# A change to a kernel

A Trainium2 kernel in raw Bass. Each change is traced through the code before it is run; then its result is given, and at the end why.

## The inputs

From the reference program:

~~~python
D_MODEL = 1024
BATCH = 1
SEQ = 256
DEPTH = 1
HEAD_DIM = 64
DIL_GROUPS = ((128, 1), (512, 4), (2048, 16))
A_HEADS_PER_GROUP = 4
A_HEADS = A_HEADS_PER_GROUP * len(DIL_GROUPS)
A_OUT = A_HEADS_PER_GROUP * HEAD_DIM
B_HEADS = 4
B_V_DIM = 2 * HEAD_DIM
B_OUT = B_HEADS * B_V_DIM
C_HEADS = 4
C_OUT = C_HEADS * HEAD_DIM
IDX_HEADS = 8
IDX_DIM = 64
TOPK_MAX = 256
D_FF = 2816
NUM_BUCKETS = 32
MAX_DISTANCE = 2048
BIAS_HEADS = A_HEADS + B_HEADS + C_HEADS
Q_BLOCK = 128
RMS_EPS = 1e-6
A_QKV_COLS = 3 * A_HEADS * HEAD_DIM
B_QK_COLS = 4 * B_HEADS * HEAD_DIM
B_V_COLS = B_HEADS * B_V_DIM
C_COLS = C_HEADS * HEAD_DIM + 2 * HEAD_DIM
IDX_COLS = IDX_HEADS * IDX_DIM + IDX_DIM + IDX_HEADS
GATE_COLS = 3 * D_MODEL
N_IN = A_QKV_COLS + B_QK_COLS + B_V_COLS + C_COLS + IDX_COLS + GATE_COLS
DEPTH_2 = 2
MEM_LEN = 256
MLA_HEADS = 8
MLA_NOPE = 64
MLA_ROPE = 32
MLA_V = 64
MLA_Q_RANK = 384
MLA_KV_RANK = 256
ROPE_BASE = 10000.0
NSA_HEADS = 8
NSA_KV_HEADS = 2
NSA_DH = 64
def setup_inputs(seed=0):
    out = dict(first_inputs(seed))
    for name, value in second_inputs(seed + 1).items():
        if name != "x":
            out[name + "_2"] = value
    return out
def setup_inputs(seed=0):
    import zlib
    import numpy as np
    out = dict(_drawn_inputs(seed))
    spreads = {}
    factors = {'diff_lambda': 6.145,
     'ffn2_norm': 3.001,
     'ln_in_g_2': 2.715,
     'ln_mem_g_2': 8.0,
     'ln_mem_b_2': 5.563,
     'mla_cq_g_2': 8.0,
     'mla_ckv_g_2': 8.0,
     'nsa_pe_k_2': 8.0,
     'nsa_w1_k_2': 3.304,
     'nsa_b1_k_2': 8.0,
     'nsa_w2_k_2': 3.446,
     'nsa_pe_v_2': 8.0,
     'nsa_b1_v_2': 8.0,
     'ffn_conv_b_2': 6.474}
    for name, (base, spread) in spreads.items():
        noise = np.random.default_rng([zlib.crc32(name.encode()), seed]).standard_normal(out[name].shape)
        drawn = base * np.exp(spread * noise) if base else spread * noise
        out[name] = __import__('jax').numpy.asarray(drawn.astype(out[name].dtype))
    for name, factor in factors.items():
        out[name] = (out[name] * factor).astype(out[name].dtype)
    return out
~~~

## The kernel

This version passes the check below. Parts that the changes do not touch are left out, as marked.

~~~python
import math
from contextlib import ExitStack
import numpy as np
import concourse.bass as bass
from concourse import mybir
F32 = mybir.dt.float32
ALU = mybir.AluOpType
ACT = mybir.ActivationFunctionType
AX = mybir.AxisListType
P = 128
T = 256
TT = T // P
D = 1024
KD = D // P
# ... lines 15 to 21 left out
BUCKETS = 32
BIAS_HEADS = 20
GROUPS = ((128, 1), (512, 4), (2048, 16))
NSEL = 64
LAYERS = 2
ALPHA = (2.0 * LAYERS) ** 0.25
# ... lines 28 to 36 left out
N_LIN = 1976
NC = 15
# ... lines 39 to 45 stand in the diff
V_CW, V_CG = 22640, 22896
V_XQT, V_XKT, V_XV = 0, 2048, 4096
RING = 4
SLOT = 4096
DOWN = (4, 4, 4, 4, 4, 2)
UPS, DOWNS = 11, len(DOWN)
FIRST_PANELS = [2] * UPS + [1] * DOWNS + [1] * 16 + [1] * 3 + [1] * 2 + [2] * UPS + [1] * DOWNS
LAYER_PANELS = [1] * 4 + [1] * 2 + [2] * 2 + [1] * 2 + [1] * 4 + [1] * 2 + [1] * 2 + [2] * UPS + [1] * DOWNS
N_FIRST, N_LAYER = len(FIRST_PANELS), len(LAYER_PANELS)
EVERY_PANEL = FIRST_PANELS + LAYER_PANELS * LAYERS
# ... lines 56 to 71 stand in the diff
    if B_H1 <= b < B_N2 or B_H2 <= b < E_X:
# ... lines 73 to 78 stand in the diff
F_UP1, F_DN1, F_UP2, F_DN2, F_DN = 0, UPS, UPS + DOWNS, 2 * UPS + DOWNS, 2 * (UPS + DOWNS)
FORM_PANELS = list(range(P_UP1, P_UP1 + UPS + DOWNS)) + list(range(P_UP2, P_UP2 + UPS + DOWNS)) + \
    [L_DN + N_LAYER * l + d for l in range(LAYERS) for d in range(DOWNS)]
PER_RSTD, PER_Y, PER_SIG, PER_NORM = 7, 14, 1, 6
STREAM, LAST = (1, 2, 6, 5, 7, 3, 4), (1, 6, 7, 5, 4, 3, 2)
def rel_bucket(n):
    n = np.asarray(n)
    nf = np.maximum(n, 1).astype(np.float32)
    half = BUCKETS // 2
# ... lines 88 to 93 left out
    flip = ident[::-1].copy()
    dist = 255 - np.arange(384)
    onehot = np.zeros((BUCKETS, 384), np.float32)
    onehot[rel_bucket(np.maximum(dist, 0)), np.arange(384)] = 1.0
# ... lines 98 to 121 left out
def at(value, per, l):
    return value if l is None else value + per * l
def unit(kind, n, tile):
    keys = T if kind == "X" else NC if kind == "K" else P * (tile + 1)
# ... lines 126 to 137 stand in the diff
ALL_UNITS = UNITS_1 + UNITS_2 + UNITS_X
MIDS_1 = sum(u["mid"] for u in UNITS_1)
# ... lines 140 to 142 left out
def two_blocks_kernel(nc, a, out):
    ctx = ExitStack()
    with ctx:
        def sb(name, shape):
            return ctx.enter_context(nc.sbuf_tensor(name, shape, F32))
        def sem(name):
            return ctx.enter_context(nc.semaphore(name))
        X = sb("x_res", [P, TT, D])
        XT = sb("x_t", [P, KD, T])
        ring = sb("ring", [P, RING, SLOT])
        W = sb("work", [P, W_END])
        shared = sb("shared", [P, 800])
        idf = sb("ident_flip", [P, 2 * P])
        small = sb("small", [P, 200])
        stat = sb("stat", [P, 232])
        ident, flip = idf[:, 0:P], idf[:, P:2 * P]
        VR, RS = stat[:, 0:48], stat[:, 48:96]
        MX, NM, SM, RC = (stat[:, 96 + 32 * j:128 + 32 * j].rearrange("p (b s) -> p b s", b=4) for j in range(4))
        ALL = ctx.enter_context(nc.psum_tensor("psum", [P, 4096], F32))
        PS, PT, PO = ALL[:, 0:2048], ALL[:, 2048:3072], ALL[:, 3072:4096]
        bias_rows = nc.dram_tensor("bias_rows", [BIAS_HEADS, 384], F32, kind="Internal").ap()
        def w(o, *shape):
            n = int(np.prod(shape))
            v = W[:, o:o + n]
            if len(shape) == 2:
                v = v.rearrange("p (a b) -> p a b", a=shape[0])
            if len(shape) == 3:
                v = v.rearrange("p (a b c) -> p a b c", a=shape[0], b=shape[1])
            if len(shape) == 4:
                v = v.rearrange("p (a b c d) -> p a b c d", a=shape[0], b=shape[1], c=shape[2])
            return v
        P1 = w(0, TT, N_ATT)
        gates = w(W_GATES, TT, 3 * D)
        QTA = w(W_QTA, 12, T)
        TB = w(W_TB, BIAS_HEADS, T)
# ... lines 178 to 183 left out
        O1 = w(W_O1, TT, D)
        QTI = w(W_O1, 5, T)
        EB = w(W_L, 2, 512)
        SCR = w(W_L, 3072)
        GB = w(W_GB, 2, D)
        dup = w(W_DUP, TT, 2, P)
        SEL = w(W_SEL, TT, T)
        score = w(W_GB, T)
# ... lines 192 to 197 stand in the diff
        qk_gain = shared[:, 0:384].rearrange("p (a b) -> p a b", a=6)
        lam_in = shared[:, 384:640].rearrange("p (a b) -> p a b", a=4)
# ... lines 200 to 215 left out
        onehot, bmask, relb = SCR[0:BUCKETS, 0:384], SCR[0:BIAS_HEADS, 384:768], SCR[0:BUCKETS, 768:788]
        P2 = w(0, TT, N_LIN)
        QM, KV, KFU = w(V_QM, TT, 768), w(V_KV, TT, D), w(V_KF, TT, 768)
        CQT, CKVT = w(V_CQT, 3, T), w(V_CKVT, 2, T)
        QTM, KTM, QTN, KTN = w(V_QTM, 8, T), w(V_KTM, 8, T), w(V_QTN, 8, T), w(V_KTN, 8, T)
        ALIBI, MEMT = w(V_ALIBI, 8, T), w(V_MEMT, KD, T)
# ... lines 222 to 244 left out
        panel_done = sem("panel_done")
        half_done = sem("half_done")
        group_free = sem("group_free")
# ... lines 248 to 257 left out
        turned_out = sem("turned_out")
        rows_ready = sem("rows_ready")
        half_ready = sem("half_ready")
# ... lines 261 to 275 left out
        unit_done = sem("unit_done")
# ... lines 277 to 281 left out
        pads_zero = sem("pads_zero")
# ... lines 283 to 288 stand in the diff
        def gain_value(k, l=None):
            dmas = [1, 1, 1, 2, 2, 2, 2]
            return at(16 * sum(dmas[:k + 1]), 96, l)
        def psum_pair(g):
            return PS[:, (g % 2) * 1024:(g % 2) * 1024 + 1024]
        def bank(b):
            return ALL[:, 512 * b:512 * b + 512]
# ... lines 296 to 309 left out
        def stationary(turned_acts, sums, first_tile):
            a1 = slice(first_tile * P, first_tile * P + P)
# ... lines 312 to 329 stand in the diff
            def load(n, parts):
                free(n)
                for dst, src in parts:
                    sp.dma_start(dst, src).then_inc(w_loaded[n % RING], 16)
# ... lines 334 to 336 left out
            def rows(src, k0, k):
                return src[k0 * P:(k0 + k) * P, :].rearrange("(k p) c -> p k c", p=P)
            def up(n0, wg, wu):
# ... lines 340 to 345 stand in the diff
            def down(n0, name):
                k0 = 0
# ... lines 348 to 356 left out
            load(P_WIN + 8, [(slot(P_WIN + 8, KD, 512), win[:, :, 4096:4608])])
            load(P_WIN + 9, [(slot(P_WIN + 9, KD, 512, 0, 200), win[:, :, 4608:4808])])
# ... lines 359 to 365 stand in the diff
            up(P_UP2, cols("ffn2_w_gate"), cols("ffn2_w_up"))
            down(P_DN2, "ffn2_w_down")
            def lay(name, l, k0, k, per):
                return a[name].rearrange("l (k p) c -> p (l k) c", p=P)[:, bass.ds(per * l + k0, k), :]
            for l in range(LAYERS):
                q = N_LAYER * l
                for j in range(4):
                    n, width = q + L_WIN + j, min(512, N_LIN - 512 * j)
# ... lines 374 to 376 left out
                for j, name in enumerate(("nsa_w1_k_2", "nsa_w1_v_2")):
                    n = q + L_CMP + j
                    dst, src = slot(n, 16, P), lay(name, l, 0, 16, 16)
# ... lines 380 to 481 left out
        def _(pe):
            mm = nc.tensor.matmul
            def arrived(n):
                slot_of, v = loaded(n)
                pe.wait_ge(w_loaded[slot_of], v)
            def group(g, l=None):
                g = at(g, G_LAYER, l)
                if g >= 2:
                    pe.wait_ge(group_free, g - 1)
                return psum_pair(g)
            def weight_stationary(n, g, acts, l=None):
                n = at(n, N_LAYER, l)
                arrived(n)
                o = group(g, l)
                for c in range(4):
                    for k in range(KD):
# ... lines 498 to 503 stand in the diff
                for j, g in enumerate(gs):
                    o = group(g, l)
                    for i in range(TT):
                        for k in range(kk):
                            c = k * pitch + j * width
# ... lines 509 to 526 stand in the diff
                for c in range(KD):
                    last = product(c, 1, 1)
                    if c % 4 == 3:
                        last.then_inc(panel_done, 1)
            def expand(n0, f0, g0, c0, turn_first_tile, turn_second_tile, h_batch, flip):
                acts = stationary(XT, XS, 0)
# ... lines 533 to 538 left out
                def head(j):
                    arrived(n0 + j)
                    group(g0 + j)
                    if c0 + j:
                        pe.wait_ge(first_out, c0 + j)
                    product(j, 1).then_inc(first_done, 1)
                    product(j, 2)
                def turn_hidden(j):
                    pe.wait_ge(hidden_rows, c0 + j + 1)
                    batch(h_batch(j), [slots[:, j % 2, i, c * P:(c + 1) * P] for c in range(2) for i in range(TT)])
                def tail(j):
                    pe.wait_ge(forms_ready, f0 + j + 1)
# ... lines 551 to 558 stand in the diff
                    product(j, 5).then_inc(part_done, 1)
# ... lines 560 to 565 stand in the diff
                turn_second_tile()
# ... lines 567 to 569 left out
                for j in range(2, UPS):
# ... lines 571 to 577 stand in the diff
                pairs = [c // 2 for c in DOWN]
                ends = [sum(pairs[:d + 1]) for d in range(DOWNS)]
# ... lines 580 to 585 left out
                for d in range(DOWNS - 2):
                    arrived(n0 + d)
                    pe.wait_ge(hidden_sums, h0 + ends[d])
                    for p in STREAM:
                        if p == 6:
                            pe.wait_ge(forms_ready, f0 + d + 1)
                        if d == 0 and p == 1:
                            pe.wait_ge(group_free, g_last)
                        if d == 0 and p == (3 if l is not None else 7):
                            pe.wait_ge(group_free, g_last + 1)
# ... lines 596 to 604 stand in the diff
                for p in LAST:
                    if p == 6:
                        pe.wait_ge(forms_ready, f0 + DOWNS)
                    last = product(DOWNS - 2, p)
# ... lines 609 to 624 stand in the diff
                    pe.wait_ge(turned_out, turn_before(b) + 1)
                c = 0
                for x in blocks:
                    rows_in, width = x.shape[0], x.shape[1]
                    last = nc.tensor.transpose(bank(turn_bank(b))[0:width, c:c + rows_in], x, ident[0:rows_in, 0:rows_in])
                    c += P
                last.then_inc(turned, 1)
            def turn_rows(b0, src, ready=None, l=None, half=None, tiles=range(TT)):
                for i in tiles:
                    if ready and half is None:
                        pe.wait_ge(rows_ready, at(ready + i, PER_Y, l))
                    for h in range(2):
                        if half is not None:
                            if h:
                                pe.wait_ge(rows_ready, at(ready + i, PER_Y, l))
                            else:
                                pe.wait_ge(half_ready, at(half + i, PER_NORM, l))
                        batch(b0 + 2 * i + h, [src[:, i, c * P:(c + 1) * P] for c in range(4 * h, 4 * h + 4)], l)
# ... lines 643 to 679 left out
            def attend(units, u0, l=None):
# ... lines 681 to 690 left out
                def turn(j):
                    x, u = units[j], u0 + j
                    if x["mid"]:
                        pe.wait_ge(mixed_ready, at(mids_before(u) + 1, MIDS_2, l))
                    else:
                        pe.wait_ge(probs_ready, at(u + 1, U2, l))
                    single = x["wide"] or (j and units[j - 1]["wide"])
                    if j >= (1 if single else 2):
                        pe.wait_ge(probs_out, at(u if single else u - 1, U2, l))
                    o = 0 if x["wide"] else (u % 2) * 512
                    for s in range(1 if x["kind"] == "B" else x["subs"]):
                        for kb in range(x["nk"]):
                            c = s * x["keys"] + kb * P
                            kw = min(P, x["keys"])
                            last = nc.tensor.transpose(PT[0:kw, o:o + P], lbuf(x, u)[:, c:c + kw], ident)
                            o += P
                    last.then_inc(probs_turned, 1)
# ... lines 708 to 724 left out
                for j in range(n + 3):
                    if j < n:
                        scores(j)
                    if 0 <= j - 2 < n:
# ... lines 729 to 737 stand in the diff
                mm(bank(turn_bank(b)), flip, raw_bias[:, 2 * c:2 * c + 2, :], start=True, stop=True).then_inc(turned, 1)
# ... lines 739 to 750 stand in the diff
                rows_stationary(P_WIN + 10 + j, [G_WIN + 10 + j], XT, KD, 512, 512)
            def turn_heads(b0, chunks):
                for c in range(0, len(chunks), 2):
                    batch(b0 + c // 2, [x[:, i, :] for x in chunks[c:c + 2] for i in range(TT)])
            def index_scores(u):
                pe.wait_ge(turned_out, B_IDX + 3)
# ... lines 757 to 782 left out
            pe.wait_ge(turned_out, B_C + 2)
            pe.wait_ge(group_free, G_WIN + 16)
# ... lines 785 to 809 stand in the diff
                    batch(E_CW + j, [CW[0:88, j, :]], l)
                pe.wait_ge(group_free, at(H_WIN + 4, G_LAYER, l))
# ... lines 812 to 815 left out
                pe.wait_ge(rows_ready, at(16, PER_Y, l))
# ... lines 817 to 832 left out
                for j in range(8):
                    src = QM if j < 4 else KFU
# ... lines 835 to 841 left out
                pe.wait_ge(turned_out, at(E_MLA + 8, B_LAYER, l))
# ... lines 843 to 851 stand in the diff
                    rows_stationary(L_WV + j, [H_WV + j], MEMT, KD, 512, 512, l)
                turn_rows(E_X1, X, 21, l, 11)
                pe.wait_ge(turned_out, at(E_X1 + 4, B_LAYER, l))
                for j in range(2):
# ... lines 856 to 864 stand in the diff
                    weight_stationary(L_UP + j, H_UP + j, XT, l)
                contract(L_DN, F_DN + DOWNS * l, H_UP + 10, UPS * (2 + l), l)
        @block.scalar
        def _(act):
# ... lines 869 to 877 left out
            def batch_out(b, dst, parts=P, l=None, scale=1.0):
                b = at(b, B_LAYER, l)
                act.wait_ge(turned, b + 1)
                n = int(np.prod(dst.shape[1:]))
                src = bank(turn_bank(b))[0:parts, 0:n]
                if len(dst.shape) == 3:
                    src = src.rearrange("p (a b) -> p a b", a=dst.shape[1])
                activation(dst, src, ACT.Copy, scale=scale).then_inc(turned_out, 1)
            def turned_rows(b0, dst, l=None, batches=range(4)):
                for c in batches:
                    i, h = c // 2, c % 2
                    batch_out(b0 + c, dst[:, 4 * h:4 * h + 4, i * P:(i + 1) * P], P, l)
            def first_copies(g0, c0, turn_second_tile, h_batch, flip):
# ... lines 891 to 902 left out
                for j in range(1, UPS):
# ... lines 904 to 911 stand in the diff
                def exps(j):
                    x, u = units[j], u0 + j
                    act.wait_ge(logits_ready, at(u + 1, U2, l))
# ... lines 915 to 943 left out
            def evacuate(n, g, dst, width, l=None):
                act.wait_ge(panel_done, at(n + 1, N_LAYER, l))
                o = psum_pair(g)
                for i in range(TT):
                    last = copy(dst(i), o[:, i * 512:i * 512 + width])
                last.then_inc(group_free, 1)
# ... lines 950 to 956 stand in the diff
            nc.scalar.preload_act_table_set(logs_and_exps)
# ... lines 958 to 1013 left out
            nc.scalar.preload_act_table_set(logs_and_exps)
# ... lines 1015 to 1022 stand in the diff
            first_copies(G_UP2, UPS, lambda: turned_rows(B_N3, XT, None, range(2, 4)), h_batch_2, lambda j: None)
# ... lines 1024 to 1087 left out
        def _(dve):
# ... lines 1089 to 1096 left out
            def rms_rows(k, gain_k, tile_in, meanwhile=lambda: None):
                for i in range(TT):
                    tile_in(i)
                    dr()
                    v.tensor_tensor_reduce(out=O1[:, i, :], in0=X[:, i, :], in1=X[:, i, :], scale=1.0, scalar=0.0,
                                           op0=ALU.mult, op1=ALU.add, accum_out=VR[:, 0:1])
                    rstd(k + i, 1, RMS_EPS, 1.0 / D, None, meanwhile if i == 0 else None)
                    dve.wait_ge(g_in, gain_value(gain_k))
                    for h, ready in enumerate((half_ready, rows_ready)):
                        c = slice(512 * h, 512 * h + 512)
                        v.scalar_tensor_tensor(O1[:, i, c], X[:, i, c], RS[:, 0:1], GB[:, 0, c], ALU.mult,
                                               ALU.mult).then_inc(ready, 1)
# ... lines 1109 to 1128 left out
            def memory_norm(i):
# ... lines 1130 to 1138 left out
                for h, ready in enumerate((half_ready, rows_ready)):
                    c = slice(512 * h, 512 * h + 512)
                    v.tensor_scalar(mem_in[:, i, c], mem_in[:, i, c], ag[:, 0:1], RS[:, 0:1], ALU.subtract,
                                    ALU.mult).then_inc(ready, 1)
            def both_tiles():
                for i in range(TT):
# ... lines 1145 to 1151 stand in the diff
                    if i == 1:
                        if h == 0:
# ... lines 1154 to 1160 stand in the diff
                        v.scalar_tensor_tensor(x, x, scale_old, o, ALU.mult, ALU.add)
                return half
            def both_halves(half):
                def tile_in(i):
                    half(i, 0)
                    half(i, 1)
                return tile_in
# ... lines 1168 to 1201 left out
            def weight_sums(f, chunks, pitch):
                n = FORM_PANELS[f]
                if f >= 2:
                    dve.wait_ge(panel_done, FORM_PANELS[f - 2] + 1)
                slot_of, value = loaded(n)
                dve.wait_ge(w_loaded[slot_of], value)
                b11, b12, b21, b22 = quarters(n, chunks, pitch)
                t2, t3, t4 = sums_of_weights(f, chunks, pitch)
                v.tensor_tensor(t3, b22, b12, ALU.subtract)
                dr()
                v.tensor_tensor(b12, b12, b11, ALU.subtract)
                dr()
                v.tensor_tensor(t2, b22, b12, ALU.subtract)
                dr()
                v.tensor_tensor(t4, b21, t2, ALU.subtract).then_inc(forms_ready, 1)
# ... lines 1217 to 1227 left out
            def hidden_sums_of(j, b):
                if b is not None:
                    dve.wait_ge(turned_out, b + 1)
                _, last = act_sums(HT[:, 2 * j:2 * j + 2, :], [x[:, j:j + 1, :] for x in HS], 1)
# ... lines 1232 to 1242 stand in the diff
                    x, y, z = [two(bank(b)) for b in ((0, 1, 2) if j % 2 == 0 else (6, 7, 3))]
                    if j >= 2:
                        hidden_sums_of(j - 2, h_batch(j - 2))
                    dve.wait_ge(first_out, c0 + j + 1)
                    dve.wait_ge(part_done, 2 * (c0 + j) + 1)
# ... lines 1248 to 1282 left out
            def attend(units, u0, l=None):
                def logits(j):
                    x, u = units[j], u0 + j
                    b, b4, n = u % 2, u % 4, x["keys"]
                    L = lbuf(x, u)
# ... lines 1288 to 1341 left out
                def output(j):
# ... lines 1343 to 1363 left out
                    for s in range(m):
                        c = {"A": n * HD, "C": 768 + (2 * n + s) * HD, "M": (2 * n + s) * HD, "X": (2 * n + s) * T}.get(
                            k, 512 + (2 * n + s) * HD)
                        dst = O1[:, i, c:c + dv]
# ... lines 1368 to 1371 left out
                    last.then_inc(unit_done, 1)
                n = len(units)
                for j in range(n + 3):
# ... lines 1375 to 1377 left out
                        mid(j - 1)
# ... lines 1379 to 1390 stand in the diff
            dve.wait_ge(group_free, G_WIN + 10)
# ... lines 1392 to 1474 left out
            for i in range(TT):
                for h in range(4):
# ... lines 1477 to 1502 stand in the diff
            memory_norm(0)
            down_sums(F_DN2, 3)
# ... lines 1505 to 1510 left out
            for l in range(LAYERS):
# ... lines 1512 to 1576 left out
                v.tensor_tensor(hidden, hidden, hexp, ALU.mult).then_inc(comp_hid, 1)
# ... lines 1578 to 1587 stand in the diff
                    for half, first in ((0, 22), (1, 0)):
                        for c in range(2):
                            src = o[:, (2 * half + c) * T:(2 * half + c + 1) * T]
                            dst = SCR[:, 1024 + (2 * half + c) * T:1024 + (2 * half + c + 1) * T]
# ... lines 1592 to 1601 left out
                f0 = F_DN + DOWNS * l
                for j in range(UPS):
                    conv(j)
# ... lines 1605 to 1611 stand in the diff
_INS = [
    "x", "rel_bias", "ffn1_norm", "ffn1_w_gate", "ffn1_w_up", "ffn1_w_down", "mix_norm", "w_in", "qk_gain",
# ... lines 1614 to 1637 left out
~~~

## The check

Each version is built for the chip and then run in the instruction-level simulator with its race detector on. The run must end, and the outputs must be finite and agree with the reference within bounds. A version can fail by a data race, a semaphore race, a deadlock, NaN or inf, wrong values, a read of memory that it has not written, or a refusal by the build. The simulator fills memory that was never written with NaN and refuses most reads of bytes that still belong to an earlier tile. The race detector takes semaphore waits and drains, with what follows from them, as order. Queue order serves between TensorE's matmuls and transposes, except in the row-tile case below; on another engine it does not order a compute instruction's write after an earlier compute instruction's read, whatever the distance. It also counts as data races, when nothing orders them, two engines on one PSUM bank and 32-partition quadrant, reads included; two matmuls from different row tiles of one tiling mode into one bank and quadrant; and two Pool instructions in which different Q7 cores both read or both write the same 16 partitions, the cores being counted from each operand's start partition. A wait on an engine's compute instruction covers its earlier compute instructions. Most reads of SBUF or PSUM bytes last written under another tensor's name are refused, padding included.

## Change 1, to the kernel above

~~~diff
--- before.py
+++ after.py
@@ -39,7 +39,7 @@
 MQ = 96
 W_GATES, W_QTA, W_TB, W_L, W_PTS, W_O1, W_GB = 9616, 15760, 18832, 23952, 25488, 27024, 29072
 W_DUP, W_SEL, W_END = 30096, 30608, 31120
-W_HT, W_HS, W_MEM, W_FORMS = 0, 5632, 9856, 11904
+W_HT, W_HS, W_MEM, W_FORMS, W_Y = 0, 5632, 9856, 11904, 20592
 V_QM, V_KV, V_KF, V_CQT, V_CKVT, V_QTM, V_KTM, V_QTN, V_KTN = (
     3952, 5488, 7536, 9072, 9840, 10352, 12400, 14448, 16496)
 V_ALIBI, V_MEMT, V_PTC, V_CWT = 18544, 20592, 22640, 23664
@@ -56,16 +56,20 @@
 (P_UP1, P_DN1, P_WIN, P_BRA, P_OUT1, P_UP2, P_DN2) = (0, 11, 17, 33, 36, 38, 49)
 (L_WIN, L_UQ, L_UKV, L_CMP, L_OUT, L_WK, L_WV, L_WQ, L_WO, L_UP, L_DN) = (
     N_FIRST + x for x in (0, 4, 5, 6, 8, 10, 12, 14, 16, 18, 29))
-(G_UP1, G_WIN, G_BRA, G_UP2) = (0, 11, 27, 33)
+(G_UP1, G_WIN, G_UP2) = (0, 11, 27)
 G_LAYER = 26
-(H_WIN, H_UQ, H_UKV, H_CMP, H_WK, H_WV, H_WQ, H_UP) = (44 + x for x in (0, 4, 6, 8, 9, 11, 13, 15))
+(H_WIN, H_UQ, H_UKV, H_CMP, H_WK, H_WV, H_WQ, H_UP) = (38 + x for x in (0, 4, 6, 8, 9, 11, 13, 15))
 (B_N1, B_H1, B_N2, B_IDX, B_A, B_B, B_C, B_O, B_Y, B_N3, B_H2, B_MEM) = (0, 4, 25, 29, 32, 38, 42, 44, 48, 52, 56, 67)
 B_LAYER = 42
 (E_X, E_CW, E_NSA, E_CQ, E_MLA, E_O, E_X1, E_OX, E_X2) = (71 + x for x in (0, 4, 6, 14, 18, 26, 30, 34, 38))
+FLIPS_MID = {j: j - 3 if j < 10 else 8 for j in range(3, UPS)}
+FLIPS_END = {9: 7, 10: 9}
+FIRST_TURNS = [x for j in range(1, UPS + 1) for x in
+               [("flip", FLIPS_MID.get(j)), ("h", j - 1), ("flip", FLIPS_END.get(j))] if x[1] is not None]
 def h_batch_1(j):
-    return B_H1 + 2 * j + 1 if j < UPS - 1 else B_H1 + 2 * j
+    return B_H1 + FIRST_TURNS.index(("h", j))
 def flip_batch(c):
-    return B_H1 + 2 * c
+    return B_H1 + FIRST_TURNS.index(("flip", c))
 def h_batch_2(j):
     return B_H2 + j
 def turn_bank(b):
@@ -73,6 +77,10 @@
         return 4
     if b in (B_N1 + 3, B_N3 + 3):
         return 3
+    if b >= E_X and (b - E_X) % B_LAYER in (E_X1 - E_X, E_X1 - E_X + 1, E_X2 - E_X, E_X2 - E_X + 1):
+        return 6 + (b - E_X) % 2
+    if b >= E_X and (b - E_X) % B_LAYER in (E_X1 - E_X + 2, E_X1 - E_X + 3, E_X2 - E_X + 2, E_X2 - E_X + 3):
+        return 4 + (b - E_X) % 2
     return 4 + b % 2
 def turn_before(b):
     return next((x for x in range(b - 1, -1, -1) if turn_bank(x) == turn_bank(b)), None)
@@ -126,12 +134,11 @@
     subs = 3 if kind == "A" else 8 if kind == "K" else 2
     return dict(kind=kind, n=n, tile=tile, keys=keys, subs=subs, pitch=512 if kind == "C" else keys, nk=1 if kind == "K" else keys // P,
                 wide=kind in "AK", mid=kind in "BK")
-UNITS_1 = [unit("A", h, i) for i in range(TT) for h in range(4)] + \
-          [unit("B", h, i) for i in range(TT) for h in range(4)] + \
+UNITS_1 = [unit("B", h, i) for i in range(TT) for h in range(4)] + \
+          [unit("A", h, i) for i in range(TT) for h in range(4)] + \
           [unit("C", h, i) for i in range(TT) for h in range(2)]
 UNITS_2 = [unit("K", 0, i) for i in range(TT)] + \
-          [unit(k, h, i) for i in range(TT) for h in range(4) for k in "SW"] + \
-          [unit("M", h, i) for i in range(TT) for h in range(4)]
+          [x for i in range(TT) for x in [unit(k, h, i) for h in range(4) for k in "SW"] + [unit("M", h, i) for h in range(4)]]
 UNITS_X = [unit("X", h, i) for i in range(TT) for h in range(2)]
 U1, U2 = len(UNITS_1), len(UNITS_2) + len(UNITS_X)
 assert U1 % 2 == 0 and U2 % 2 == 0
@@ -192,6 +199,7 @@
         top8 = w(W_GB + T, 8)
         bvec = w(W_DUP, 384)
         HT = w(W_HT, KF, T)
+        Y = w(W_Y, TT, D)
         HS = [w(W_HS + 1408 * k, KF // 2, P) for k in range(3)]
         XS = [w(W_O1 + 512 * k, KD // 2, P) for k in range(3)]
         slots = w(W_L, 2, 5, 256)
@@ -283,6 +291,8 @@
         bias_mm = sem("bias_mm")
         bias_vec = sem("bias_vec")
         x_in = [sem(f"x_in{i}") for i in range(TT)]
+        branch_done, branch_used = sem("branch_done"), sem("branch_used")
+        ident_in = sem("ident_in")
         c_in, g_in, d_out, h_in, s_in = (sem(x) for x in (
             "consts_in", "gain_in", "bias_stored", "bias_in", "first_gains_in"))
         t_in, m_in, p_in, done = (sem(x) for x in ("tables_in", "mem_in", "params_in", "stored"))
@@ -312,18 +322,23 @@
             a2 = slice((1 - first_tile) * P, (1 - first_tile) * P + P)
             even, odd = turned_acts[:, 0::2, :], turned_acts[:, 1::2, :]
             return {1: even[:, :, a1], 2: odd[:, :, a1], 3: sums[2], 4: odd[:, :, a2], 5: sums[0], 6: sums[1], 7: even[:, :, a2]}
+        def branch_bank(j, i, h):
+            return bank({"a": (0, 1, 2, 3), "c": (6, 7, 0, 1), "b": (2, 3, 6, 7)}[j][2 * h + i])
         def totals(l):
             order = (5, 6, 7, 3, 0, 1, 2) if l is None else (5, 6, 7, 0, 1, 2, 3)
             return {p: bank(b) for p, b in zip(STREAM, order)}
         block = ctx.enter_context(nc.Block())
         @block.sync
         def _(sp):
-            for i in range(TT):
+            def x_tile(i):
                 sp.dma_start(X[:, i, :], a["x"][0, i * P:(i + 1) * P, :]).then_inc(x_in[i], 16)
-            sp.dma_start(idf[:, :], a["c_ident"]).then_inc(c_in, 16)
-            sp.dma_start(onehot, a["c_onehot"]).then_inc(c_in, 16)
-            sp.dma_start(bmask, a["c_mask"]).then_inc(c_in, 16)
-            sp.dma_start(relb, a["rel_bias"]).then_inc(c_in, 16)
+            def bias_inputs():
+                sp.dma_start(onehot, a["c_onehot"]).then_inc(c_in, 16)
+                sp.dma_start(bmask, a["c_mask"]).then_inc(c_in, 16)
+                sp.dma_start(relb, a["rel_bias"]).then_inc(c_in, 16)
+            x_tile(0)
+            sp.dma_start(idf[:, :], a["c_ident"]).then_inc(ident_in, 16)
+            x_tile(1)
             def free(n):
                 if n >= RING:
                     sp.wait_ge(panel_done, n - RING + 1)
@@ -340,6 +355,8 @@
                 for j in range(UPS):
                     n, c = n0 + j, 256 * j
                     load(n, [(slot(n, KD, 512, 0, 256), wg(c)), (slot(n, KD, 512, 256, 256), wu(c))])
+                    if n == 0:
+                        bias_inputs()
             def cols(name):
                 v = a[name][0].rearrange("(k p) c -> p k c", p=P)
                 return lambda c: v[:, :, bass.ds(c, 256)]
@@ -359,7 +376,7 @@
             for j in range(6):
                 n = P_WIN + 10 + j
                 load(n, [(slot(n, KD, 512), win[:, :, C_GATE + 512 * j:C_GATE + 512 * j + 512])])
-            for j, (name, k) in enumerate((("w_branch_a", 2), ("w_branch_b", 4), ("w_branch_c", 2))):
+            for j, (name, k) in enumerate((("w_branch_a", 2), ("w_branch_c", 2), ("w_branch_b", 4))):
                 load(P_BRA + j, [(slot(P_BRA + j, k, D), rows(a[name][0], 0, k))])
             for j in range(2):
                 load(P_OUT1 + j, [(slot(P_OUT1 + j, 4, D), rows(a["w_out"][0], 4 * j, 4))])
@@ -498,6 +515,16 @@
                         last = mm(o[:, c * T:(c + 1) * T], ring[:, n % RING, k * 512 + c * P:k * 512 + (c + 1) * P],
                                   acts[:, k, :], start=(k == 0), stop=(k == KD - 1))
                 last.then_inc(panel_done, 1)
+            def rows_entry(n, g, width, turn_tile, l=None):
+                n = at(n, N_LAYER, l)
+                arrived(n)
+                o = group(g, l)
+                for i in range(TT):
+                    turn_tile(i)
+                    for k in range(KD):
+                        last = mm(o[:, i * 512:i * 512 + width], XT[:, k, i * P:(i + 1) * P],
+                                  ring[:, n % RING, k * 512:k * 512 + width], start=(k == 0), stop=(k == KD - 1))
+                last.then_inc(panel_done, 1)
             def rows_stationary(n, gs, acts, kk, pitch, width, l=None):
                 n = at(n, N_LAYER, l)
                 arrived(n)
@@ -509,18 +536,20 @@
                             last = mm(o[:, i * 512:i * 512 + width], acts[:, k, i * P:(i + 1) * P],
                                       ring[:, n % RING, c:c + width], start=(k == 0), stop=(k == kk - 1))
                 last.then_inc(panel_done, 1)
-            def residual_product(n0, acts, l=None):
+            def residual_product(n0, acts, banks, turn_tile, l=None):
                 n0 = at(n0, N_LAYER, l)
                 def product(c, i, h):
                     o = (c % 4) * D + h * 512
-                    return mm((PT, PO)[i][:, h * 512:(h + 1) * 512], acts[:, c, i * P:(i + 1) * P],
+                    return mm(bank(banks[2 * i + h]), acts[:, c, i * P:(i + 1) * P],
                               ring[:, (n0 + c // 4) % RING, o:o + 512], start=(c == 0), stop=(c == KD - 1))
+                turn_tile(0)
                 for c in range(KD):
                     if c % 4 == 0:
                         arrived(n0 + c // 4)
                     for h in range(2):
                         last = product(c, 0, h)
                 last.then_inc(half_done, 1)
+                turn_tile(1)
                 for c in range(KD):
                     last = product(c, 1, 0)
                 last.then_inc(half_done, 1)
@@ -551,8 +580,7 @@
                     if j == 0:
                         pe.wait_ge(acts_ready, a0 + 1)
                     product(j, 6).then_inc(part_done, 1)
-                    if j:
-                        flip(j - 1)
+                    flip(FLIPS_MID.get(j))
                     if j == 0:
                         pe.wait_ge(acts_ready, a0 + 2)
                     product(j, 7)
@@ -560,6 +588,7 @@
                     if j:
                         turn_hidden(j - 1)
                     product(j, 4)
+                    flip(FLIPS_END.get(j))
                     product(j, 3).then_inc(panel_done, 1)
                 turn_first_tile()
                 head(0)
@@ -571,7 +600,7 @@
                     head(j)
                     tail(j)
                 return lambda: turn_hidden(UPS - 1)
-            def contract(n0, f0, g_last, h0, l=None, turn_hidden=None, between=None):
+            def contract(n0, f0, g_last, h0, l=None, turn_hidden=None, between={}):
                 n0 = at(n0, N_LAYER, l)
                 g_last = at(g_last, G_LAYER, l)
                 acts, sums = stationary(HT, HS, 1), totals(l)
@@ -596,9 +625,9 @@
                         last = product(d, p)
                         if d == 0 and p == 7 and turn_hidden:
                             turn_hidden()
+                        if (d, p) in between:
+                            between[d, p]()
                     last.then_inc(panel_done, 1)
-                if between:
-                    between()
                 arrived(n0 + DOWNS - 2)
                 arrived(n0 + DOWNS - 1)
                 pe.wait_ge(hidden_sums, h0 + KF // 2)
@@ -609,16 +638,13 @@
                     if p == LAST[-1]:
                         last.then_inc(panel_done, 1)
                     product(DOWNS - 1, p).then_inc(panel_done if p == LAST[-1] else final, 1)
-            def wide_product(n, kk, g0, acts):
-                halves = [group(g0), group(g0 + 1)]
+            def branch_product(n, j, i, h, k, acts):
                 arrived(n)
-                for c in range(kk):
-                    for h in range(2):
-                        for i in range(TT):
-                            o = c * D + h * 512
-                            last = mm(halves[h][:, i * 512:(i + 1) * 512], acts[:, c, i * P:(i + 1) * P],
-                                      ring[:, n % RING, o:o + 512], start=(c == 0), stop=(c == kk - 1))
-                last.then_inc(panel_done, 1)
+                for c in range(k):
+                    o = c * D + h * 512
+                    last = mm(branch_bank(j, i, h), acts[:, c, i * P:(i + 1) * P], ring[:, n % RING, o:o + 512],
+                              start=(c == 0), stop=(c == k - 1))
+                return last
             def batch(b, blocks, l=None):
                 b = at(b, B_LAYER, l)
                 if turn_before(b) is not None:
@@ -729,9 +755,10 @@
                         turn(j - 2)
                     if 0 <= j - 3:
                         value(j - 3)
-            pe.wait_ge(c_in, 64)
-            mm(PO[0:BIAS_HEADS, 0:384], relb, onehot, start=True, stop=True).then_inc(bias_mm, 1)
+            pe.wait_ge(ident_in, 16)
             def flip_biases(c):
+                if c is None:
+                    return
                 pe.wait_ge(h_in, 16)
                 b = flip_batch(c)
                 pe.wait_ge(turned_out, turn_before(b) + 1)
@@ -739,12 +766,15 @@
             def turn_tile(b0, ready, half, i):
                 turn_rows(b0, O1, ready, None, half, [i])
                 pe.wait_ge(turned_out, b0 + 2 * i + 2)
-            turn_last = expand(P_UP1, F_UP1, G_UP1, 0, lambda: turn_tile(B_N1, 1, 1, 0), lambda: turn_tile(B_N1, 1, 1, 1),
+            def turn_and_biases():
+                turn_tile(B_N1, 1, 1, 1)
+                pe.wait_ge(c_in, 48)
+                mm(bank(7)[0:BIAS_HEADS, 0:384], relb, onehot, start=True, stop=True).then_inc(bias_mm, 1)
+            turn_last = expand(P_UP1, F_UP1, G_UP1, 0, lambda: turn_tile(B_N1, 1, 1, 0), turn_and_biases,
                                h_batch_1, flip_biases)
             contract(P_DN1, F_DN1, G_UP1 + 10, 0, None, turn_last)
-            turn_rows(B_N2, O1, 3, None, 3)
-            pe.wait_ge(turned_out, B_N2 + 4)
-            for j in range(9):
+            rows_entry(P_WIN, G_WIN, 512, lambda i: turn_tile(B_N2, 3, 3, i))
+            for j in range(1, 9):
                 rows_stationary(P_WIN + j, [G_WIN + j], XT, KD, 512, 512)
             rows_stationary(P_WIN + 9, [G_WIN + 9], XT, KD, 512, 200)
             def gate(j):
@@ -785,25 +815,64 @@
             pe.wait_ge(relu_ready, 8)
             pe.wait_ge(pads_zero, 4)
             attend(UNITS_1, 0)
-            turn_rows(B_O, O1, 5)
+            def turn_branch(b, chunks):
+                batch(b, [O1[:, i, c * P:(c + 1) * P] for c in chunks for i in range(TT)])
+            pe.wait_ge(unit_done, U1)
+            turn_branch(B_O, (0, 1))
+            turn_branch(B_O + 1, (6, 7))
+            pe.wait_ge(turned_out, B_O + 2)
+            for h in range(2):
+                for i in range(TT):
+                    last = branch_product(P_BRA, "a", i, h, 2, XT[:, 0:2, :])
+            last.then_inc(panel_done, 1)
+            for i in range(TT):
+                last = branch_product(P_BRA + 1, "c", i, 0, 2, XT[:, 6:8, :])
+            last.then_inc(branch_done, 1)
+            pe.wait_ge(rows_ready, 6)
+            turn_branch(B_O + 2, (2, 3))
+            turn_branch(B_O + 3, (4, 5))
+            pe.wait_ge(branch_used, 1)
+            for i in range(TT):
+                last = branch_product(P_BRA + 1, "c", i, 1, 2, XT[:, 6:8, :])
+            last.then_inc(panel_done, 1)
             pe.wait_ge(turned_out, B_O + 4)
-            for j, (k0, k) in enumerate(((0, 2), (2, 4), (6, 2))):
-                wide_product(P_BRA + j, k, G_BRA + 2 * j, XT[:, k0:k0 + k, :])
-            turn_rows(B_Y, O1, 7)
-            pe.wait_ge(turned_out, B_Y + 4)
-            residual_product(P_OUT1, XT)
+            pe.wait_ge(branch_used, 2)
+            for h in range(2):
+                last = branch_product(P_BRA + 2, "b", 0, h, 4, XT[:, 2:6, :])
+            last.then_inc(branch_done, 1)
+            for h in range(2):
+                last = branch_product(P_BRA + 2, "b", 1, h, 4, XT[:, 2:6, :])
+            last.then_inc(panel_done, 1)
+            def turn_mix(i):
+                turn_rows(B_Y, Y, 7, tiles=[i])
+                pe.wait_ge(turned_out, B_Y + 2 * i + 2)
+            residual_product(P_OUT1, XT, (0, 1, 2, 3), turn_mix)
             turn_last = expand(P_UP2, F_UP2, G_UP2, UPS, lambda: turn_tile(B_N3, 9, 5, 0), lambda: turn_tile(B_N3, 9, 5, 1),
                                h_batch_2, lambda j: None)
-            def turn_memory():
-                for b in range(4):
+            def turn_memory(b):
+                def turn():
                     i, h = b // 2, b % 2
                     pe.wait_ge(rows_ready, 11 + i)
                     batch(B_MEM + b, [mem_in[:, i, c * P:(c + 1) * P] for c in range(4 * h, 4 * h + 4)])
-            contract(P_DN2, F_DN2, G_UP2 + 10, UPS, None, turn_last, turn_memory)
+                return turn
+            contract(P_DN2, F_DN2, G_UP2 + 10, UPS, None, turn_last, {(3, p): turn_memory(b) for b, p in enumerate((2, 5, 3, 4))})
             for l in range(LAYERS):
-                turn_rows(E_X, X, 13, l, 9)
-                pe.wait_ge(turned_out, at(E_X + 4, B_LAYER, l))
-                for j in range(4):
+                def turn_tile_of(b0, src, ready, half, l):
+                    def turn(i):
+                        turn_rows(b0, src, ready, l, half, [i])
+                        pe.wait_ge(turned_out, at(b0 + 2 * i + 2, B_LAYER, l))
+                    return turn
+                def turn_mixed(b0, units, ready, l):
+                    def turn(i):
+                        if i == 0:
+                            pe.wait_ge(unit_done, at(units, U2, l))
+                            turn_rows(b0, O1, None, l, None, [0])
+                        else:
+                            turn_rows(b0, O1, ready, l, None, [1])
+                        pe.wait_ge(turned_out, at(b0 + 2 * i + 2, B_LAYER, l))
+                    return turn
+                rows_entry(L_WIN, H_WIN, 512, turn_tile_of(E_X, X, 13, 9, l), l)
+                for j in range(1, 4):
                     rows_stationary(L_WIN + j, [H_WIN + j], XT, KD, 512, min(512, N_LIN - 512 * j), l)
                 pe.wait_ge(p_in, at(PARAMS, PARAMS, l))
                 for j in range(2):
@@ -843,9 +912,7 @@
                 pe.wait_ge(comp_used, at(1, 1, l))
                 pe.wait_ge(pads_zero, 5 + l)
                 attend(UNITS_2, U1, l)
-                turn_rows(E_O, O1, 19, l)
-                pe.wait_ge(turned_out, at(E_O + 4, B_LAYER, l))
-                residual_product(L_OUT, XT, l)
+                residual_product(L_OUT, XT, (6, 7, 4, 5), turn_mixed(E_O, U1 + TT + 12, 19, l), l)
                 for j in range(2):
                     weight_stationary(L_WK + j, H_WK + j, MEMT, l)
                 for j in range(2):
@@ -856,9 +923,7 @@
                     weight_stationary(L_WQ + j, H_WQ + j, XT, l)
                 pe.wait_ge(group_free, at(H_WQ + 2, G_LAYER, l))
                 attend(UNITS_X, U1 + len(UNITS_2), l)
-                turn_rows(E_OX, O1, 23, l)
-                pe.wait_ge(turned_out, at(E_OX + 4, B_LAYER, l))
-                residual_product(L_WO, XT, l)
+                residual_product(L_WO, XT, (6, 7, 4, 5), turn_mixed(E_OX, U1 + len(UNITS_2) + 2, 23, l), l)
                 turn_rows(E_X2, X, 25, l, 13)
                 pe.wait_ge(turned_out, at(E_X2 + 4, B_LAYER, l))
                 for j in range(UPS):
@@ -904,8 +969,9 @@
                     if j > 1:
                         first(j)
                     silu(j - 1)
-                    flip(j - 1)
+                    flip(FLIPS_MID.get(j))
                     hidden(j - 1)
+                    flip(FLIPS_END.get(j))
                 silu(UPS - 1)
                 hidden(UPS - 1)
             def attend(units, u0, l=None):
@@ -950,7 +1016,8 @@
             logs_and_exps = "natural_log_exp_and_others"
             nc.scalar.preload_act_table_set(logs_and_exps)
             def flipped(c):
-                batch_out(flip_batch(c), TB[:, 2 * c:2 * c + 2, :])
+                if c is not None:
+                    batch_out(flip_batch(c), TB[:, 2 * c:2 * c + 2, :])
             rstd_tiles(0)
             turned_rows(B_N1, XT, None, range(2))
             first_copies(G_UP1, 0, lambda: turned_rows(B_N1, XT, None, range(2, 4)), h_batch_1, flipped)
@@ -1015,8 +1082,11 @@
             act.wait_ge(sig_in, 1)
             activation(lam[:, 2:4], lam[:, 0:2], ACT.Exp).then_inc(sig_exp, 1)
             attend(UNITS_1, 0)
+            batch_out(B_O, XT[:, 0:2, :])
+            batch_out(B_O + 1, XT[:, 6:8, :])
             rstd(7, 8)
-            turned_rows(B_O, XT)
+            batch_out(B_O + 2, XT[:, 2:4, :])
+            batch_out(B_O + 3, XT[:, 4:6, :])
             turned_rows(B_Y, XT)
             rstd_tiles(8)
             turned_rows(B_N3, XT, None, range(2))
@@ -1145,7 +1215,7 @@
                     v.tensor_copy(stat[:, 224 + i:225 + i], stat[:, 0:1]).then_inc(rows_ready, 1)
             def gains_in(k, l=None):
                 return lambda: dve.wait_ge(g_in, gain_value(k, l))
-            def residual(n, number, scale_new, scale_old, l=None):
+            def residual(n, number, banks, scale_new, scale_old, l=None):
                 def half(i, h):
                     if i == 0 and h == 0:
                         dve.wait_ge(half_done, at(2 * number - 1, 4, l))
@@ -1154,7 +1224,7 @@
                             dve.wait_ge(half_done, at(2 * number, 4, l))
                         else:
                             dve.wait_ge(panel_done, at(n + 1, N_LAYER, l))
-                    x, o = X[:, i, 512 * h:512 * h + 512], (PT, PO)[i][:, h * 512:(h + 1) * 512]
+                    x, o = X[:, i, 512 * h:512 * h + 512], bank(banks[2 * i + h])
                     if scale_old == 1.0:
                         v.scalar_tensor_tensor(x, o, scale_new, x, ALU.mult, ALU.add)
                     else:
@@ -1232,11 +1302,12 @@
                 last.then_inc(hidden_sums, 1)
             def down_sums(f0, d):
                 weight_sums(f0 + d, DOWN[d], D)
-            def network(g0, f0, c0, b_last_turn, h_batch):
+            def network(g0, f0, c0, b_last_turn, h_batch, then=lambda: None):
                 dve.wait_ge(turned_out, b_last_turn)
                 mid, last = act_sums(XT, XS, 0)
                 mid.then_inc(acts_ready, 1)
                 last.then_inc(acts_ready, 1)
+                then()
                 for j in range(UPS):
                     s, o = slots[:, j % 2, :, :], corners(j)
                     two = lambda x: x.rearrange("p (a b) -> p a b", a=2)
@@ -1379,12 +1450,13 @@
                     if 0 <= j - 3:
                         output(j - 3)
                 dr()
-            dve.wait_ge(bias_mm, 1)
-            v.tensor_tensor(bvec[0:BIAS_HEADS, :], PO[0:BIAS_HEADS, 0:384], bmask, ALU.add).then_inc(bias_vec, 1)
             rms_rows(0, 0, lambda i: dve.wait_ge(x_in[i], 16))
             weight_sums(F_UP1, KD, 512)
-            weight_sums(F_UP1 + 1, KD, 512)
-            network(G_UP1, F_UP1, 0, B_N1 + 4, h_batch_1)
+            def bias_and_second_panel():
+                dve.wait_ge(bias_mm, 1)
+                v.tensor_tensor(bvec[0:BIAS_HEADS, :], bank(7)[0:BIAS_HEADS, 0:384], bmask, ALU.add).then_inc(bias_vec, 1)
+                weight_sums(F_UP1 + 1, KD, 512)
+            network(G_UP1, F_UP1, 0, B_N1 + 4, h_batch_1, bias_and_second_panel)
             for d in range(2, DOWNS):
                 down_sums(F_DN1, d)
             rms_rows(2, 1, *gathered(0, 0.5, 1.0))
@@ -1477,26 +1549,45 @@
                     x = ob[:, i, h * P:(h + 1) * P]
                     last = v.scalar_tensor_tensor(x, x, RS[:, 4 * i + h:4 * i + h + 1], bo_gain, ALU.mult, ALU.mult)
                 last.then_inc(rows_ready, 1)
-            for j in range(3):
-                dve.wait_ge(panel_done, P_BRA + j + 1)
-                last_branch = j == 2
-                for h, i in [(h, i) for i in range(TT) for h in range(2)] if last_branch else \
-                        [(h, i) for h in range(2) for i in range(TT)]:
-                    y = O1[:, i, 512 * h:512 * h + 512]
-                    dst = y if j == 0 else SCR[:, 512 * (2 * h + i):512 * (2 * h + i) + 512]
-                    last = v.tensor_tensor(dst, psum_pair(G_BRA + 2 * j + h)[:, i * 512:(i + 1) * 512],
-                                           gates[:, i, j * D + 512 * h:j * D + 512 * h + 512], ALU.mult)
-                    if i == TT - 1:
-                        last.then_inc(group_free, 1)
-                    if j:
-                        dr()
-                        last = v.tensor_tensor(y, y, dst, ALU.add)
-                        if last_branch and h:
-                            last.then_inc(rows_ready, 1)
-                dr()
+            def gated(j, i, h, into):
+                g = "abc".index(j) * D + 512 * h
+                return v.tensor_tensor(into, branch_bank(j, i, h), gates[:, i, g:g + 512], ALU.mult)
+            def part(i, h):
+                return SCR[:, 512 * (2 * h + i):512 * (2 * h + i) + 512]
+            def y(i, h):
+                return Y[:, i, 512 * h:512 * h + 512]
+            dve.wait_ge(panel_done, P_BRA + 1)
+            for h in range(2):
+                for i in range(TT):
+                    last = gated("a", i, h, y(i, h))
+            last.then_inc(branch_used, 1)
+            for h in range(2):
+                if h == 0:
+                    dve.wait_ge(branch_done, 1)
+                else:
+                    dve.wait_ge(panel_done, P_BRA + 2)
+                for i in range(TT):
+                    last = gated("c", i, h, part(i, h))
+                if h == 0:
+                    last.then_inc(branch_used, 1)
+                dr()
+                for i in range(TT):
+                    v.tensor_tensor(y(i, h), y(i, h), part(i, h), ALU.add)
+            dr()
+            for i in range(TT):
+                if i == 0:
+                    dve.wait_ge(branch_done, 2)
+                else:
+                    dve.wait_ge(panel_done, P_BRA + 3)
+                for h in range(2):
+                    gated("b", i, h, part(i, h))
+                dr()
+                for h in range(2):
+                    last = v.tensor_tensor(y(i, h), y(i, h), part(i, h), ALU.add)
+                last.then_inc(rows_ready, 1)
             weight_sums(F_UP2, KD, 512)
             weight_sums(F_UP2 + 1, KD, 512)
-            rms_rows(8, 2, both_halves(residual(P_OUT1 + 1, 1, 1.0, 1.0)))
+            rms_rows(8, 2, both_halves(residual(P_OUT1 + 1, 1, (0, 1, 2, 3), 1.0, 1.0)))
             network(G_UP2, F_UP2, UPS, B_N3 + 4, h_batch_2)
             down_sums(F_DN2, 2)
             dve.wait_ge(m_in, 48)
@@ -1578,10 +1669,10 @@
                 v.tensor_copy(stat[:, 224:225], hexp[:, 0:1]).then_inc(group_free, 1)
                 attend(UNITS_2, U1, l)
                 both_tiles()
-                layer_norm(15, gains_in(4, l), l, residual(L_OUT + 1, 2, 1.0, ALPHA, l))
+                layer_norm(15, gains_in(4, l), l, residual(L_OUT + 1, 2, (6, 7, 4, 5), 1.0, ALPHA, l))
                 attend(UNITS_X, U1 + len(UNITS_2), l)
                 both_tiles()
-                layer_norm(17, gains_in(5, l), l, residual(L_WO + 1, 3, 1.0, ALPHA, l))
+                layer_norm(17, gains_in(5, l), l, residual(L_WO + 1, 3, (6, 7, 4, 5), 1.0, ALPHA, l))
                 def conv(j):
                     dve.wait_ge(panel_done, at(L_UP + j + 1, N_LAYER, l))
                     o = psum_pair(H_UP + j)
@@ -1605,7 +1696,9 @@
                     silu_product(UPS * (2 + l) + j, EB[:, (H_UP + j) % 2, :], SCR[:, 1536:2048])
                     dr()
                     hidden_sums_of(j, None)
-                for d in range(DOWNS):
+                    if j in (UPS - 3, UPS - 2):
+                        down_sums(f0, j - (UPS - 3))
+                for d in range(2, DOWNS):
                     down_sums(f0, d)
                 tile_in, meanwhile = gathered(2 + l, 1.0, ALPHA, l)
                 layer_norm(19, gains_in(6, l), l, first_half(tile_in), meanwhile)
~~~

### Trace

1. Hunks in order.
   - W_Y=20592 and Y [P,2,1024] inside work.
   - G_BRA's six groups removed, so G_UP2=27 and H_* start at 38.
   - Flips placed by FIRST_TURNS. New turn banks for E_X1 and E_X2.
   - UNITS_1 puts B before A. UNITS_2 goes tile by tile.
   - New semaphores branch_done, branch_used, ident_in. branch_bank is added. Bias inputs are loaded after panel 0.
   - Branch panels become a, c, b. rows_entry is added. residual_product takes banks and a turn per tile.
   - contract takes a `between` dict. wide_product becomes branch_product.
   - The bias matmul moves to bank 7 after head(0). Layers get turn_tile_of and turn_mixed.
   - ACT: four separate B_O batches and the flip order. DVE: bias add inside network, gated branches into Y, two down_sums moved earlier.

2. Flip numbering. Mid flips: j=3..9 give 0..6, and 10 gives 8. End flips: 9 gives 7, 10 gives 9. That is 10 flips plus 11 hidden turns = 21, and B_H1=4 plus 21 is B_N2=25. PE issues mid flip, turn_hidden(j-1), end flip. ACT does `flip(FLIPS_MID.get(j))`, `hidden(j - 1)`, `flip(FLIPS_END.get(j))`, the same order.

3. Group counts. Groups 0..10 and 11..26 are followed by 27. The DVE's group_free increments for the branches are gone with them. G_UP2 stays odd (33 to 27) and H_WIN stays even (44 to 38), so pair parities hold.

4. Is the bias matmul in bank 7 ordered against later writes of that bank? The DVE reads it before `weight_sums(F_UP1 + 1, KD, 512)`, and tail(1) waits `forms_ready` 2, so tail(1) follows the read. head(1) issues product(1,2) without that wait. For j odd the banks are 6, 7, 3, and which one product 2 writes is in left-out lines. Undecided.

5. Does the bias input survive in SCR? onehot, bmask and relb fill SCR 0:788, inside slots[:,0] (0:1280). ACT's first(0) may start after head(0), before the bias matmul. Its destination row is left out; row 4 (1024:1280) would miss the inputs. Undecided. The DMA side is closed by `pe.wait_ge(c_in, 48)`, three DMAs at 16 each, and ident has its own wait of 16.

6. Branch banks, index 2h+i. a: h0 0,1 and h1 2,3. c: h0 6,7 and h1 0,1. b: tile 0 in 2,6 and tile 1 in 3,7. Matmuls for a and c h0 follow `pe.wait_ge(unit_done, U1)`, so attention's PSUM reads are over. c h1 rewrites 0,1 after branch_used 1, which the last gated a posts. b rewrites 2,3,6,7 after branch_used 2, after c h0 was read. Closed.

7. Residual in 0..3 for w_out. Tile 0 writes 0,1 after rows_ready 7, past the DVE's read of c h1. Tile 1 writes 2,3 after rows_ready 8, past b. Sound. The next head(0) starts after tile 0 of the norm, so banks 2,3 may still be awaiting the tile 1 residual; whether product(0,2) touches bank 2 is left out.

8. Y at 20592..22640 lies in TB (18832..23952). Its first write follows panel_done P_BRA+1, which follows unit_done U1, so TB readers are finished. Drains separate gated c, the add, gated b and the last add. MEMT reuses the span only after the B_Y turns read it. Closed by the `dve.wait_ge(panel_done, P_BRA + 1)` line.

9. XT under the branches: B_O blocks go c then i, matching XT[:, 0:2, :] as (2,256). B_Y overwrites XT only after `turned`, which covers PE's earlier b products. No fault.

10. Memory turns inside contract at (3,2),(3,5),(3,3),(3,4) use bank 4, outside totals' 5,6,7,3,0,1,2. rows_ready 11 is posted by memory_norm(0), before down_sums 3. The place of memory_norm(1) is left out; ahead of down_sums 5 there is no cycle.

11. Early down_sums in layers: at j=8 panel L_DN needs UP panel 7 done, which conv(8) implies. At j=9 L_DN+1 needs UP panel 8. No deadlock.

12. turn_mixed for L_OUT. len(UNITS_2) = 2 + 12 + 12 = 26, and the wait is unit_done U1+14: both K units and tile 0's twelve. The O1 rows of tile 0 are then finished. The old turn_rows(E_O, O1, 19) waited rows_ready 19 and 20, posted by both_tiles() after the whole of attend. The new tile 0 waits for neither.

13. What follows on PE: turns E_O and E_O+1 into banks 4,5, a wait for turned_out (ACT), then tile 0 of residual_product with banks (6,7,4,5), so bank 6 for h=0 and bank 7 for h=1, `start=(c == 0)`. Banks 6,7 are PO. PS holds scores and PT the transposed probabilities (`PT[0:kw, o:o + P]`), which leaves PO for the value products that DVE's output(j) reads; value's own lines are left out.

14. Are the last outputs ordered before that write? Tile 1's units 14..25 include the final two, n-2 and n-1, whose value results sit in both PO banks if alternated. Their DVE reads are announced by unit_done up to U1+26 or by rows_ready 19/20. PE has waited only for U1+14, ACT's turned_out and w_loaded. A reuse wait in value could cover older outputs, but output(25) comes after the last value on PE. ACT's shown batch_out waits `turned`, a PE signal, so it brings no order after the DVE's last two outputs. rows_ready 20 comes only in turn(1), after both chains of tile 0.

15. Is there timing slack? Eight transposes and two ACT copies stand between, but that is no semaphore order. TensorE write against VectorE read in one bank and quadrant is a collision under the Trainium skill's PSUM page, whatever the addresses. The UNITS_X call repeats it: it waits U1+26+2 of 4 units, then writes 6,7.

16. E_X1 turns in banks 6,7 for tile 0 follow half_ready, after the DVE residual read them; 4,5 for tile 1 likewise. Those close.

17. Weighing: the removed rows_ready wait ahead of the tile 0 residual leaves the last value reads of banks 6,7 unordered with new matmuls, in both attentions of each layer. The reservation is that value's lines are left out. Steps 4, 5 and 7 are possible earlier conflicts of the same class. The forecast is a data race on PSUM banks 6 and 7.

Verdict before the run: it fails with a data race (chance of passing: 35 in 100).

### Result

The version failed with a data race.

~~~text
PsumBankConflict: PSUM bank conflict (core 0): PE WRITE(psum) and the earlier DVE READ(psum) both use PSUM bank 6, partitions 0-31, and nothing orders them: the earlier instruction is DVE instruction #1005 and engine PE is only synchronized with DVE instructions through #1002.
Prior Instruction I-8434 : DVE TensorScalarPtr out=[dt.float32@work_set+28368:[[31120, 128], [1, 64]]] in=[dt.float32@psum_set+3136:[[4096, 128], [1, 64]], dt.float32@stat_set+193:[[232, 128], [1, 1]]] op0=AluOpType.mult reverse0=False op1=AluOpType.bypass reverse1=False apply_transpose=False is_tensor_scalar_addr=False is_scalar_tensor_tensor=False is_tensor_tensor_scan=False negate_second_output=False  update:S[unit_done]++1
Current Instruction I-3044 :  PE Matmult wait:S[w_loaded3]>=336 out=[dt.float32@psum_set+3072:[[4096, 128], [1, 512]]] in=[dt.float32@ring_set+12288:[[16384, 128], [1, 512]], dt.float32@x_t_set:[[2048, 128], [1, 128]]] start_tensor_calc=True stop_tensor_calc=False tile_size=(128, 128) tile_position=(0, 0) 
~~~

## Trying a fix

Step 14 found it, and step 17 forecast it: PE instruction I-3044 writes bank 6 while DVE read #1005, I-8434 with its `unit_done` increment, is unordered; PE knows DVE only through #1002. A wait for the attention's last unit must precede tile 0's product, at both calls.

~~~diff
--- before.py
+++ after.py
@@ -863,9 +863,10 @@
                         pe.wait_ge(turned_out, at(b0 + 2 * i + 2, B_LAYER, l))
                     return turn
-                def turn_mixed(b0, units, ready, l):
+                def turn_mixed(b0, units, all_units, ready, l):
                     def turn(i):
                         if i == 0:
                             pe.wait_ge(unit_done, at(units, U2, l))
                             turn_rows(b0, O1, None, l, None, [0])
+                            pe.wait_ge(unit_done, at(all_units, U2, l))
                         else:
                             turn_rows(b0, O1, ready, l, None, [1])
@@ -913,5 +914,5 @@
                 pe.wait_ge(pads_zero, 5 + l)
                 attend(UNITS_2, U1, l)
-                residual_product(L_OUT, XT, (6, 7, 4, 5), turn_mixed(E_O, U1 + TT + 12, 19, l), l)
+                residual_product(L_OUT, XT, (6, 7, 4, 5), turn_mixed(E_O, U1 + TT + 12, U1 + len(UNITS_2), 19, l), l)
                 for j in range(2):
                     weight_stationary(L_WK + j, H_WK + j, MEMT, l)
@@ -924,5 +925,5 @@
                 pe.wait_ge(group_free, at(H_WQ + 2, G_LAYER, l))
                 attend(UNITS_X, U1 + len(UNITS_2), l)
-                residual_product(L_WO, XT, (6, 7, 4, 5), turn_mixed(E_OX, U1 + len(UNITS_2) + 2, 23, l), l)
+                residual_product(L_WO, XT, (6, 7, 4, 5), turn_mixed(E_OX, U1 + len(UNITS_2) + 2, U1 + U2, 23, l), l)
                 turn_rows(E_X2, X, 25, l, 13)
                 pe.wait_ge(turned_out, at(E_X2 + 4, B_LAYER, l))
~~~

The waits count 46 and 50 units, plus 30 in the second layer, so every output read of banks 6 and 7 precedes the new products. Tile 0 is still turned early. PE has already issued every value product, so no cycle arises. The main risk is a hidden fault later on: `rows_entry` in layer 1 may write bank 0 while tile 1's totals remain unread, which rests on left-out lines. A pass is more likely than not. Chance of passing: 77 in 100.

The patched version passed the check.

The run confirms the cause for `L_OUT` and the absence, under the check, of the `rows_entry` conflict named as a risk; the patched version was not run on a chip. The two new `unit_done` waits cure the fault. They keep tile 0's early turn and give up the overlap of its residual product with the attention's last output reads. No run tested the wait at `L_WO` alone.

## Why change 1 failed

A new accumulation group must be ordered after the last access by another engine to each PSUM bank and quadrant it writes, which its operands' readiness need not give by itself. The removed `turn_rows(E_O, O1, 19, l)` gave both: it waited for `rows_ready`, posted by `both_tiles()` after the whole attention.

The hazard is real on a chip if the two accesses overlap in time: the Trainium skill's PSUM page says the hardware does not arbitrate a TensorE write against a VectorE read in one bank and quadrant.

The trace in hindsight. The forecast was right. Steps 12 to 14 decided it: the lost `rows_ready` wait, banks 6 and 7, and the unordered last two units. The message names the earlier of them, unit 24, in bank 6.

Step 14 overstates: "PE has waited only for U1+14, ACT's turned_out and w_loaded". The printed `turn` also waits for `probs_ready` or `mixed_ready`, though the message shows that none of PE's waits reached #1005.

Step 13 inferred the value banks by elimination, since value's lines are left out; psum+3136 confirms bank 6. Steps 4, 5 and 7 stayed open on left-out lines. The patched version leaves those places unchanged, so its pass settles them for the check. The repeat at UNITS_X in step 15 was not run unpatched; the patched version adds the wait there too.

To carry over. When a change lets a matmul group start earlier, check for each PSUM bank and quadrant it writes that the last access by another engine is ordered before it, by a wait or a chain of waits, and not just that the data it consumes is ready.
